# A change to a kernel

A Trainium2 kernel in Tile. Each change is traced through the code before it is run; then its result is given, and at the end why.

## The inputs

From the reference program:

~~~python
D_MODEL = 1024
BATCH = 1
SEQ = 512
DEPTH = 2
CTX_LEN = 256
GRID_W = 64
N_EVEN = (DEPTH + 1) // 2
N_ODD = DEPTH // 2
EPS = 1e-6
RET_HEADS = 4
RET_HEAD_DIM = D_MODEL // 8
RET_W = RET_HEADS * RET_HEAD_DIM
RET_CHUNK = 128
ROPE_BASE = 10000.0
ROPE_PAIRS = (RET_HEAD_DIM // 8, 3 * RET_HEAD_DIM // 16, 3 * RET_HEAD_DIM // 16)
CONV_CH = D_MODEL // 2
CONV_K = 31
EVEN_IN = 4 * RET_W + 2 * CONV_CH
EVEN_MIX = RET_W + CONV_CH
POOL_CH = D_MODEL // 2
POOL_WINDOWS = (2, 4, 8, 16)
POOL_GROUPS = len(POOL_WINDOWS)
POOL_GC = POOL_CH // POOL_GROUPS
SG_CH = D_MODEL // 2
SG_GROUPS = 4
SG_GC = SG_CH // SG_GROUPS
SG_CHUNK = 128
ODD_IN = POOL_CH + 2 * SG_CH
ODD_MIX = POOL_CH + SG_CH
D_FF = ((8 * D_MODEL // 3 + 255) // 256) * 256
kernel_name = 'hybrid_retention_conformer_pool_gmlp_prefix_dit'
_first_inputs = setup_inputs
_narrow_inputs = setup_inputs
~~~

The reference program's inputs, by name, type and shape:

~~~text
x: float32 [1, 512, 1024]
c: float32 [1, 1024]
ctx: float32 [1, 256, 1024]
c_ctx: float32 [1024]
ada_w: float32 [2, 1024, 6144]
ada_b: float32 [2, 6144]
norm_w: float32 [2, 2, 1024]
even_w_in: float32 [1, 1024, 3072]
even_w_out: float32 [1, 1024, 1024]
ret_decay_logit: float32 [1, 2, 4]
conv_dw_w: float32 [1, 31, 512]
conv_ln_w: float32 [1, 512]
conv_ln_b: float32 [1, 512]
odd_w_in: float32 [1, 1024, 1536]
odd_w_out: float32 [1, 1024, 1024]
pool_w: float32 [1, 4, 128, 128]
pool_scale: float32 [1, 512]
sg_ln_w: float32 [1, 512]
sg_ln_b: float32 [1, 512]
sg_w: float32 [1, 4, 128, 128]
sg_b: float32 [1, 4, 128]
ffn_w_gate: float32 [2, 1024, 2816]
ffn_w_up: float32 [2, 1024, 2816]
ffn_w_down: float32 [2, 2816, 1024]
final_norm_w: float32 [1024]
~~~

## The kernel

This version passes the check below. Parts that the changes do not touch are left out, as marked.

~~~python
from contextlib import ExitStack
import numpy as np
import concourse.bass as bass
import concourse.tile as tile
from concourse import mybir
from concourse._compat import with_exitstack
F32 = mybir.dt.float32
F32R = mybir.dt.float32r
BF16 = mybir.dt.bfloat16
AF = mybir.ActivationFunctionType
ALU = mybir.AluOpType
P = 128
D = 1024
KD = 8
T = 512
C = 256
NH = 4
CONV_K = 31
DFF = 2816
EPS = 1e-6
WINDOWS = (2, 4, 8, 16)
GRID_W = 64
# ... lines 23 to 29 stand in the diff
Q_AT = (5, 6, 6, 7)
Q_REST = (0.1, 0.1, 0.2, 0.2)
G_AT = (12.0, 17.0, 22.0, 27.0)
CTX_AT = (30.0, 34.0) + tuple(43.0 + 1.8 * i for i in range(8))
CSS_AT = 26.0
LW_AT = 42.0
# ... lines 36 to 40 left out
AR_BUFS = 3
ADA_AHEAD = 6
PUT_DMA = range(4, 8)
WAYS = ((19, None), (20, "slots"), (21, "slots"), (22, "f"), (23, None))
R0_AT = 4.0
PREP_D = ((0, 1), (0, 4), (1, 4))
N0 = 5
# ... lines 48 to 54 stand in the diff
PREPARED = 3
AT_ONCE = 4
LATE = 2
SIDE = 5
SIDE_FIRST = 1
SIDE_EACH = 2
# ... lines 61 to 70 stand in the diff
V_FIN = 128
V_CLW = 136
V_CLB = 140
V_PSC = 144
V_CW = 148
V_N = 272
K_ID = 0
K_EDGE = 128
K_LW = 154
# ... lines 80 to 86 left out
        lo = np.clip(t - left, 0, T - 1)
        hi = np.clip(t + right, 0, T - 1)
# ... lines 89 to 91 left out
def shape_constants():
# ... lines 93 to 106 left out
    def angles(ps, pr, pc):
        parts = []
        for q, n in zip((ps, pr, pc), PAIRS):
            freq = np.float32(10000.0) ** (-np.arange(n, dtype=np.float32) / np.float32(n))
            parts.append(q[:, None].astype(np.float32) * freq[None, :].astype(np.float32))
        return np.concatenate(parts, -1).astype(np.float32)
# ... lines 113 to 124 left out
class Plan:
    INTO = {"PE": 0.29, "DVE": 0.13, "ACT": 0.13, "POOL": 0.2, "DMA": 1.4}
    def __init__(self):
        self.on = False
        self.inside = False
        self.agenda = []
        self.filler = []
        self.lead = 0.3
        self.table = None
        self.before = {}
    def begin(self):
        self.on = True
# ... lines 137 to 141 left out
        self.begun = set()
        self.pending = set()
        self.table = None
    def keys(self, ap):
        o = ap.offset % 1024
        return [(ap.name, b) for b in range(o // 128, (o + max(1, ap.free_size()) - 1) // 128 + 1)]
    def ready(self, *aps):
        return max((self.written.get(k, 0.0) for a in aps for k in self.keys(a)), default=0.0)
    def start(self, eng, ins, out=None):
        r = self.ready(*ins)
        if out is not None:
            r = max(r, self.read.get(self.before.get(out.name), 0.0))
        return max(self.free[eng], r + self.INTO[eng] if r else 0.0)
    def run(self, eng, us, ins, out):
        if not self.on:
            return
        at = self.start(eng, ins, out)
# ... lines 159 to 163 left out
        end = at + us
        self.free[eng] = end
        for k in self.keys(out):
            self.written[k] = end
        self.begun.add(out.name)
# ... lines 169 to 172 left out
        self.agenda.sort(key=lambda e: e[0])
# ... lines 174 to 209 left out
def trunk_kernel(ctx: ExitStack, tc: tile.TileContext, A, out: bass.AP):
    nc = tc.nc
    const = ctx.enter_context(tc.tile_pool(name="const", bufs=1))
    xres = ctx.enter_context(tc.tile_pool(name="xres", bufs=1))
    wraw = ctx.enter_context(tc.tile_pool(name="wraw", bufs=4))
    whl = ctx.enter_context(tc.tile_pool(name="whl", bufs=5))
# ... lines 216 to 218 left out
    banks = {"g": list(range(8))}
    held = [None] * 8
    cnt = [0]
    def nm(s):
        cnt[0] += 1
        return f"{s}{cnt[0]}"
    def slot(dt=F32, cols=T):
        return act.tile([P, cols], dt, name=nm("a"), tag="act")
# ... lines 227 to 230 left out
        plan.before[t.name], held[b] = held[b], t.name
        return t
    def by_use(bs):
        return sorted(bs, key=lambda b: plan.read.get(held[b], 1e9 if held[b] in plan.begun else 0.0))
# ... lines 235 to 241 left out
    gate = []
    def noted(op, fixed=0.06):
        def f(**kw):
            latest[0] = op(**kw).ins
            us = fixed + kw["in0"].free_size() / 945
            dve[0] += us
            plan.run("DVE", us, [v for n, v in kw.items() if hasattr(v, "free_size") and n != "out"], kw["out"])
        return f
    def pooled(op):
        def f(**kw):
            op(**kw)
            us = 0.35 if "in0" in kw and "in1" not in kw else 0.3 + 0.165 * kw["out"].free_size()
            plan.run("POOL", us, [v for n, v in kw.items() if hasattr(v, "free_size") and n != "out"], kw["out"])
        return f
    def ACT(**kw):
        last_act[0] = nc.scalar.activation(**kw).ins
        table = kw["func"] if kw["func"] in (AF.Exp, AF.Silu, AF.Gelu, AF.Sigmoid) else None
        more = [kw[n] for n in ("scale", "bias") if hasattr(kw.get(n), "free_size")]
        us = 0.1 + kw["in_"].free_size() / 1200 + 0.09 * len(more) + (1.3 if table and table != plan.table else 0.0)
        if plan.on:
            plan.table = table or plan.table
        plan.run("ACT", us, [kw["in_"]] + more, kw["out"])
# ... lines 264 to 270 left out
        nc.tensor.matmul(ps, L, R, start=start, stop=stop)
        plan.run("PE", us, (L, R), ps)
    def add_dma(out, in_):
        nc.gpsimd.dma_start(out=out, in_=in_, accum_op=ALU.add)
        if plan.on:
            plan.free["POOL"] = plan.start("POOL", (out, in_)) + 1.04
        plan.run("DMA", 0.1 + 4.2 * in_.free_size() / 1024, (out, in_), out)
    TT = noted(nc.vector.tensor_tensor)
# ... lines 279 to 282 left out
    vec = const.tile([P, V_N], F32, name="vec")
# ... lines 284 to 302 left out
    cbx = const.tile([P, D], F32, name="cbx")
    filler = []
    pace = {"rate": 0.0, "due": 0.0, "place": False, "lead": LEAD}
    def place(piece):
        at = latest[0]
# ... lines 308 to 314 left out
    def tick(us):
# ... lines 316 to 324 left out
        elif filler:
            pace["due"] += us * pace["rate"]
            while filler and pace["due"] >= filler[0][0]:
                cost, piece = filler.pop(0)
# ... lines 329 to 334 left out
        agenda.sort(key=lambda e: e[0])
# ... lines 336 to 338 left out
    def drain(keep=0):
        while len(filler) > keep:
            place(filler.pop(0)[1])
    def low_part(lo, src, hi, name):
        def steps():
            by_dma = name in DL
# ... lines 345 to 358 left out
    def split_w(raw, cols, name, pool=None):
        hi = (pool or whl).tile([P, 1024], F32R, name=nm("wh"), tag="wh")
        lo = (pool or whl).tile([P, 1024], F32R, name=nm("wl"), tag="wl")
# ... lines 362 to 364 left out
    def load_w(w, k0, kn, c0, cn, name=None):
        per = 1024 // cn
        res = []
        with tc.high_priority(offset=AHEAD):
            for a in range(0, kn, per):
                n = min(kn - a, per)
                raw = wraw.tile([P, 1024], F32, name=nm("raw"), tag="raw")
                r0 = (k0 + a) * P
                nc.sync.dma_start(out=raw[:, :n * cn].rearrange("p (k c) -> p k c", c=cn),
                                  in_=w[r0:r0 + n * P, c0:c0 + cn].rearrange("(k p) c -> p k c", p=P))
                with ExitStack() as behind:
                    for ins in gate:
                        behind.enter_context(tc.issue_after(ins))
                    hi, lo = split_w(raw[:, :n * cn], n * cn, name)
                for k in range(n):
                    s = slice(k * cn, (k + 1) * cn)
                    res.append((hi[:, s], lo[:, s]))
        return res
    extra = [None]
    def feeder(order):
        raw = []
        W = {o[3]: [] for o in order}
        todo = list(order)
        def fetch():
            if len(raw) < len(order):
                w, r0, c0 = order[len(raw)][:3]
                r = wraw.tile([P, 1024], F32, name=nm("raw"), tag="raw")
# ... lines 392 to 409 left out
        MM(ps, L, R, start=first, stop=last)
        tick(4 * R.shape[1] / 2400)
    def split(src, cols=T, name=None):
        hi = slot(F32R)
        lo = slot(F32R)
        ACT(out=hi[:, :cols], in_=src, func=AF.Copy)
        low_part(lo[:, :cols], src, hi[:, :cols], name)
        return hi[:, :cols], lo[:, :cols]
    def mm3(ps, L, R, first, last):
        (lh, ll), (rh, rl) = L, R
        MM(ps, lh, rl, start=first, stop=False)
        MM(ps, lh, rh, start=False, stop=False)
        MM(ps, ll, rh, start=False, stop=last)
# ... lines 423 to 425 left out
    def paired(tiles, operands, after=lambda k: None):
# ... lines 427 to 434 left out
    def gemm(w, kn, c0, ntile, rhs, evac, k0=0, name=None):
        cn = ntile * P
        per = 1024 // cn
        ps = [bank() for _ in range(ntile)]
        for ka in range(0, kn, per):
            kb = min(kn, ka + per)
            W = load_w(w, k0 + ka, kb - ka, c0, cn, name)
            for i in range(ntile):
                for k in range(ka, kb):
                    hi, lo = W[k - ka]
                    s = slice(i * P, (i + 1) * P)
                    mm3(ps[i], (hi[:, s], lo[:, s]), rhs[k], k == 0, k == kn - 1)
        for i in range(ntile):
            evac(i, ps[i])
    def gemm_acc(w, k0, kn, rhs, gate, name=None):
        for half in range(2):
            def ev(i, ps):
                d = half * 4 + i
                STT(out=xT[d], in0=ps, scalar=gate[:, d:d + 1], in1=xT[d], op0=ALU.mult, op1=ALU.add)
            gemm(w, kn, half * 512, 4, rhs, ev, k0, name)
    def rstd_diag(ss, mean_scale):
        n = ss.shape[1]
        nt = n // P
# ... lines 458 to 481 left out
        TT(out=sums[1], in0=sums[0], in1=sums[1], op=ALU.add)
        return sums[1]
    def norm_half(c, sums, scales, h, ready):
# ... lines 485 to 488 left out
        nt = n // P
# ... lines 490 to 493 left out
        TS(out=v, in0=p4[:, :nt], scalar1=1.0 / D, scalar2=EPS, op0=ALU.mult, op1=ALU.add)
# ... lines 495 to 497 left out
        a, s = scales()
# ... lines 499 to 505 left out
        def sub():
            k, kw = late.pop(0)
            STT(**kw)
            ready.append(k)
        for k in range(KD):
# ... lines 511 to 516 left out
            late.append((k, dict(out=lo, in0=t, scalar=s[:, k:k + 1], in1=hi.bitcast(F32),
                                 op0=ALU.add, op1=ALU.subtract)))
# ... lines 519 to 524 left out
        gate[:] = latest[0], last_act[0]
    def residuals(last, finish, prep=(), at_once=AT_ONCE, end=False):
# ... lines 527 to 529 left out
        def residual(d, i, ps, put, sums):
# ... lines 531 to 533 left out
            if end and (i, d) == (1, KD - 1):
# ... lines 535 to 543 left out
            if switch[0]:
                ACT(out=first, in_=q[:, :4], func=switch.pop())
                switch.append(None)
            if end and (i, d) == (1, KD - 2):
# ... lines 548 to 552 left out
            if sums:
                TT(out=q, in0=sums.pop(), in1=q, op=ALU.add)
# ... lines 555 to 558 left out
        for i, c in enumerate(HALVES):
            sums = []
            d = 0
            while d < KD:
                m = at_once if i == d == 0 else 1
                for j, (ps, put) in enumerate(last(range(d, d + m), c)):
                    plan.spawn(residual(d + j, i, ps, put, sums))
                    for _ in range(prep.count((i, d + j))):
# ... lines 567 to 570 left out
    def bridge(last, scales, head, prepare, prep, at_once=AT_ONCE):
        h = [(slot(F32R), slot(F32R)) for _ in range(KD)]
        ready = [[], []]
        prepare_next[0] = prepare
        residuals(last, lambda i, sums: norm_half(HALVES[i], sums, scales, h, ready[i]), prep, at_once)
        for i, c in enumerate(HALVES):
            for k in head(c, h):
                plan.until(lambda: k in ready[i])
        return h
    def put_of(d, ps, c, gate):
        return lambda: STT(out=xT[d][:, c], in0=ps, scalar=gate[:, d:d + 1], in1=xT[d][:, c],
                           op0=ALU.mult, op1=ALU.add)
    def last_of(W, rhs, gate):
        def last(ds, c):
            ps = [bank()[:, :256] for _ in ds]
            for k in range(4):
                for d, p in zip(ds, ps):
# ... lines 588 to 595 stand in the diff
            fetch()
        for _ in range(PREPARED):
            prepare()
        with tc.manual_schedule(engines=by_hand):
            banks.update(g=list(range(7)), m=[7])
            plan.begin()
            switch[0] = func
            h = bridge(last_of(W, rhs, gate), scales, lambda c, h: head(V, c, h), prepare, prep)
            end()
            plan.on = False
        banks.update(g=list(range(BANKS_G)), m=list(range(BANKS_G, 8)))
        return h
    def gate_half(W, sg):
        def head(c, h):
            ps = [bank() for _ in range(4)]
            late = LATE if c.start else 0
            for k in range(KD):
                yield k
                for i in range(4):
                    for j in range(k + 1) if i == 3 and k == late else (k,) if i < 3 or k > late else ():
                        mm3(ps[i][:, :256], cols_of(W[j], i), (h[j][0][:, c], h[j][1][:, c]), j == 0, j == KD - 1)
            for i in range(4):
                ACT(out=sg[i][:, c], in_=ps[i][:, :256], func=AF.Silu)
        return head
    def scale_vec(scale, l, i):
        a = const.tile([P, KD], F32, name=nm("av"))
        o = V_NORM + (2 * l + i) * 8
        STT(out=a, in0=scale, scalar=1.0, in1=vec[:, o:o + 8], op0=ALU.add, op1=ALU.mult)
        return a
    mods = {}
    araw = [None]
    def row_dot(raw, row, dst, last=True):
        STT(out=raw if last else dump, in0=raw, scalar=1.0, in1=row, op0=ALU.mult, op1=ALU.mult, accum_out=dst)
    def ada(l, m):
        acc = const.tile([P, KD], F32, name=nm("acc"))
        md = const.tile([P, KD], F32, name=nm("mod"))
        mods[(l, m)] = md
        def piece(d):
            def f():
                raw = araw[0].tile([P, D], F32, name=nm("ar"), tag="ar", bufs=AR_BUFS)
                r0 = m * D + d * P
                nc.sync.dma_start(out=raw, in_=A["ada_wT"][l, r0:r0 + P, :])
                row_dot(raw, cbx, acc[:, d:d + 1])
                if d == KD - 1:
                    o = V_ADAB + 48 * l + 8 * m
# ... lines 641 to 646 stand in the diff
        todo = [(m, d) for m in which for d in range(KD)]
        for m in which:
            mods[(0, m)] = const.tile([P, KD], F32, name=nm("mod"))
        def load():
            if len(raws) == len(todo):
                return
            m, d = todo[len(raws)]
            w = A["ada_wT"][0, m * D + d * P:m * D + (d + 1) * P, :]
            if len(raws) < n_ar:
                raw = araw[0].tile([P, D], F32, name=nm("ar"), tag="ar", bufs=AR_BUFS)
                nc.sync.dma_start(out=raw, in_=w)
                raws[(m, d)] = raw[:, :T], raw[:, T:]
            else:
                raws[(m, d)] = slot(), slot()
                for i, raw in enumerate(raws[(m, d)]):
                    nc.sync.dma_start(out=raw, in_=w[:, i * T:(i + 1) * T])
        def piece(m, d, i):
            def f():
                row_dot(raws[(m, d)][i], cbx[:, i * T:(i + 1) * T], accs[m][:, d, i:i + 1])
                if i:
                    load()
                if i and d == KD - 1:
                    acc = accs[m]
                    TT(out=mods[(0, m)], in0=acc[:, :, 0], in1=acc[:, :, 1], op=ALU.add)
                    o = V_ADAB + 8 * m
                    TT(out=mods[(0, m)], in0=mods[(0, m)], in1=vec[:, o:o + 8], op=ALU.add)
            return f
        return load, [(0.65, piece(m, d, i)) for m, d in todo for i in range(2)]
    def even_start(pool):
        w_in = A["even_w_in"]
        def load_ada(k):
            raws = []
            for m in range(2):
                if k < HOLD:
                    raw = pool.tile([P, D], F32, name=nm("ar"), tag="ar", bufs=START_BUFS)
                else:
                    raw = whl.tile([P, D], F32, name=nm("ar"), tag=("wh", "wl")[m])
                r0 = m * D + k * P
                nc.sync.dma_start(out=raw, in_=A["ada_wT"][0, r0:r0 + P, :])
                raws.append(raw)
            return raws
        crow = []
        for i in range(2):
            cr = pool.tile([P, D], F32, name=nm("ar"), tag="ar", bufs=START_BUFS)
            nc.gpsimd.dma_start(out=cr[0:1, :], in_=A["c2"][i:i + 1, :])
# ... lines 692 to 694 left out
        def load_wr(k):
            wr = wraw.tile([P, D], F32, name=nm("raw"), tag="raw")
            nc.sync.dma_start(out=wr, in_=w_in[k * P:(k + 1) * P, 2048:3072])
            wrs.append(wr)
        cacc = const.tile([P, 2, KD], F32, name="cacc")
        acol = const.tile([P, KD], F32, name="acol")
        xacc = const.tile([P, 2, KD], F32, name="xacc")
        adab = vec[:, V_ADAB:V_ADAB + 16].rearrange("p (m d) -> p m d", m=2)
        cbc = pool.tile([P, D], F32, name="cbc")
        hx = []
        def warm(n, rhs):
            ps = bank()
            for _ in range(n):
                MM(ps[:, :256], ones, rhs[:, :256], start=True, stop=True)
        def c_rows(i, cb):
            for j in range(2):
                s = slice(j * T, (j + 1) * T)
                ps = bank()
                MM(ps, ones[0:1, :], crow[i][0:1, s], start=True, stop=True)
                yield lambda s=s, ps=ps: ACT(out=cb[:, s], in_=ps, func=AF.Silu)
        def dots(k, m):
            row_dot(raws[k][m], cbx, xacc[:, m, k:k + 1], last=False)
        def cols(k):
            TT(out=xacc[:, :, k:k + 1], in0=xacc[:, :, k:k + 1], in1=adab[:, :, k:k + 1], op=ALU.add)
            STT(out=acol[:, k:k + 1], in0=xacc[:, 1, k:k + 1], scalar=1.0, in1=vec[:, V_NORM + k:V_NORM + k + 1],
                op0=ALU.add, op1=ALU.mult)
        def hi_of(src):
            hi = slot(F32R)
            ACT(out=hi, in_=src, func=AF.Copy)
            return hi
        def lo_of(src, hi):
            lo = slot(F32R)
            TT(out=lo, in0=src, in1=hi.bitcast(F32), op=ALU.subtract)
            return lo
        def ctx_dot(k, m):
            row_dot(raws[k][m], cbc, cacc[:, m, k:k + 1])
        Wq = []
        q_raw = []
        def q_load():
            wr = wraw.tile([P, 1024], F32, name=nm("raw"), tag="raw")
# ... lines 735 to 738 left out
        def q_split():
            n = len(Wq)
            Wq.append(split(q_raw[n // 2][:, n % 2 * T:(n % 2 + 1) * T], name='q'))
        raws.append(load_ada(0))
        nc.sync.dma_start(out=vec, in_=A["vec"])
        load_wr(0)
        lg = const.tile([P, 8], F32, name="lg")
        z1 = sm(8, "z1")
        TS(out=z1, in0=lgz, scalar1=-1.0, scalar2=None, op0=ALU.mult)
        TT(out=z1, in0=z1, in1=lgz, op=ALU.min)
# ... lines 749 to 751 left out
        for k in range(KD):
# ... lines 753 to 778 left out
            if k == 4:
                rows = list(c_rows(0, cbx))
        for f in rows:
            f()
        TT(out=sums[1], in0=sums[0], in1=sums[1], op=ALU.add)
# ... lines 784 to 791 left out
        rows = list(c_rows(1, cbc))
# ... lines 793 to 806 left out
        ps = [bank() for _ in range(8)]
        ps = ps[4:] + ps[:4]
        for k in range(KD):
# ... lines 810 to 813 left out
            else:
                W = [(wh[0], lo_of(wrs[k][:, :T], wh[0]))]
# ... lines 816 to 824 left out
            if k:
                W = [(wh[0], lo_of(wrs[k][:, :T], wh[0]))]
# ... lines 827 to 857 left out
        for _ in range(N0):
# ... lines 859 to 869 left out
    def even_mix(dpool, hx, us, ctx_cols, cacc, lg, nlg, Wq):
        araw[0] = dpool
# ... lines 872 to 876 left out
        order = [(w_in, 2 * b * P, c0, name, name) for c0, name in ((1536, "g"), (512, "k"), (1024, "v")) for b in range(4)]
# ... lines 878 to 882 left out
        W, fetch, prepare = feeder(order)
        for _ in range(2):
# ... lines 885 to 896 left out
        def tap(i, n):
            def f():
                j = order_j[n]
                wcol = cwc[:, i * CONV_K + j:i * CONV_K + j + 1]
                o, src = span(j)
                if n == 0:
                    cv[i] = slot()
                    ACT(out=cv[i], in_=us[i], func=AF.Copy, scale=wcol)
                else:
                    STT(out=cv[i][:, o], in0=us[i][:, src], scalar=wcol, in1=cv[i][:, o], op0=ALU.mult, op1=ALU.add)
# ... lines 907 to 930 left out
        for n, piece in enumerate(late):
            taps.insert(LATE_STEP * n, piece)
        for n, piece in enumerate(ada(0, 2)):
# ... lines 934 to 964 left out
        for i, ps in paired(range(NH), lambda i, k: (cols_of(Wq[k], i), hx[k])):
            Q.append(rope(ps, T, rope_x[0], rope_x[1]))
        sg = []
# ... lines 968 to 971 left out
        ps = [bank() for _ in range(4)]
# ... lines 973 to 982 left out
        def state_decay():
            for lt in range(2):
                for d in range(2):
                    k0 = K_LW + 2 * lt + d
# ... lines 987 to 992 left out
        for i, ps in paired(range(NH), lambda i, k: (cols_of(W["k"][k], i), hx[k])):
            kx.append(rope(ps, T, rope_x[0], rope_x[1]))
        kc = []
        for j, ps in paired(range(2), lambda j, k: (cols_of(hc[k], j), W["k"][k]), lambda k: k < KD - 1 and after(k)):
# ... lines 997 to 1008 left out
        for j, ps in paired(range(2), lambda j, k: (cols_of(hc[k], j), W["v"][k])):
# ... lines 1010 to 1057 left out
        for j, ps in paired(range(4), lambda j, k: (cols_of(hx[k], j), W["v"][k]), freed):
# ... lines 1059 to 1161 left out
        def side_taps(n):
            for _ in range(min(n, len(side))):
                j = side.pop(0)
                o, src = span(j)
# ... lines 1166 to 1172 left out
        plan.filler = filler
        plan.begin()
        filler.append((0.0, lambda: plan.spawn(conv_norm())))
        load, dots = ada_ahead((3, 4), 3)
        for _ in range(ADA_AHEAD):
# ... lines 1178 to 1212 left out
        banks.update(g=by_use(range(5)), m=by_use([5, 6, 7])[::-1])
        ps = [bank() for _ in range(4)]
# ... lines 1215 to 1237 left out
        banks.update(g=by_use(range(7)), m=[7])
        a = []
        def scales():
            if not a:
                drain()
                a.append(scale_vec(mods[(0, 4)], 0, 1))
            return a[0], mods[(0, 3)]
        sg4 = [slot() for _ in range(4)]
        h = bridge(last, scales, gate_half(W["f"], sg4), prepare, PREP_D, 1)
        plan.on = False
        return h, sg4
    def v_half(V, c, h):
        tiles = range(c.start // P, c.stop // P)
        ps = [bank() for _ in tiles]
        v_banks.extend(ps)
        for k in range(KD):
            yield k
            for j, p in zip(tiles, ps):
                s = slice(j * P, (j + 1) * P)
# ... lines 1257 to 1259 left out
    def v_end():
        for ps in v_banks:
            v = slot()
            ACT(out=v, in_=ps, func=AF.Gelu)
            vn.append(v)
    def odd_layer(dpool, hx):
        w_in = A["odd_w_in"]
        bcr = [dpool.tile([P, T], F32, name=f"bc{i}") for i in range(3)]
        for i in range(3):
            nc.scalar.dma_start(out=bcr[i], in_=A["rows"][i:i + 1, :].partition_broadcast(P))
        sgw = dpool.tile([P, T], F32, name="sgw")
        nc.scalar.dma_start(out=sgw, in_=A["sg_wT"])
        plw = dpool.tile([P, T], F32, name="plw")
        nc.scalar.dma_start(out=plw.rearrange("p (g d) -> p g d", g=4),
                            in_=A["pool_w"].rearrange("g c d -> c g d"))
        for v in vn:
# ... lines 1276 to 1283 left out
            TS(out=v, in0=v, scalar1=mv[:, 0:1], scalar2=r[:, 0:1], op0=ALU.subtract, op1=ALU.mult)
# ... lines 1285 to 1287 left out
        pw = split(plw)
        pooled = []
        def ev_p(i, ps):
# ... lines 1291 to 1294 left out
            t = dpool.tile([P, n], F32, name=nm("pp"), tag="pp", bufs=2)
            nc.vector.memset(t[:, 0:PAD], 0.0)
            nc.vector.memset(t[:, PAD + T:], 0.0)
            ACT(out=t[:, PAD:PAD + T], in_=ps, func=AF.Copy)
            cur, span, ln = t, 1, n
            while span < w:
                nx = dpool.tile([P, n], F32, name=nm("pq"), tag="pq", bufs=2)
# ... lines 1302 to 1306 left out
            STT(out=m, in0=cur[:, o:o + T], scalar=1.0 / w, in1=t[:, PAD:PAD + T], op0=ALU.mult, op1=ALU.subtract)
            ko = K_EDGE + sum(x - 1 for x in WINDOWS[:i])
            for a0, n0, kk in ((0, left, ko), (T - right, right, ko + left)):
                if n0:
                    TT(out=m[:, a0:a0 + n0], in0=cur[:, o + a0:o + a0 + n0], in1=kst[:, kk:kk + n0], op=ALU.mult)
                    TT(out=m[:, a0:a0 + n0], in0=m[:, a0:a0 + n0], in1=t[:, PAD + a0:PAD + a0 + n0],
                       op=ALU.subtract)
            pooled.append(split(m))
        gemm(w_in, KD, 0, 4, hx, ev_p, name='op')
        u = []
        def ev_u(i, ps):
            t = slot()
            ACT(out=t, in_=ps, func=AF.Gelu)
            u.append(t)
        gemm(w_in, KD, 512, 4, hx, ev_u, name='ou')
        pool_cat = []
        for g in range(4):
            s = slice(g * P, (g + 1) * P)
# ... lines 1325 to 1327 left out
            ACT(out=t, in_=ps, func=AF.Copy, scale=vec[:, V_PSC + g:V_PSC + g + 1])
            pool_cat.append(split(t))
        sg_cat = []
        for g in range(4):
            ps = bank()
            for n in range(4):
                nc.tensor.matmul(ps[:, n * P:(n + 1) * P], vn[n][:, g * P:(g + 1) * P],
                                 sgw[:, g * P:(g + 1) * P], start=True, stop=True)
            t = slot()
            TT(out=t.rearrange("p (n q) -> p n q", n=4), in0=ps.rearrange("p (n q) -> p n q", n=4),
               in1=bcr[2][:, g * P:(g + 1) * P].unsqueeze(1).broadcast_to([P, 4, P]), op=ALU.add)
# ... lines 1339 to 1380 stand in the diff
            self.last.append(None)
            return len(self.loads) - 1
        def fetch(self):
            while len(self.raws) < len(self.loads):
                n = len(self.raws)
                if n >= self.RAWS and self.last[n - self.RAWS] >= len(self.made):
                    return
                key, w, r0, rows, c0, cn = self.loads[n]
                own = n % self.RAWS >= 4
                raw = (self.pool if own else wraw).tile([P, 1024], F32, name=nm("raw"), tag="rawx" if own else "raw",
                                                        **({"bufs": self.RAWS - 4} if own else {}))
# ... lines 1392 to 1398 stand in the diff
                self.last[u] = n
            self.preps.append((key, sums))
            return n
        def sums(self, n):
            while self.summed < min(n, len(self.preps)):
                f = self.preps[self.summed][1]
                self.summed += 1
                if f:
                    f()
        def ahead(self, n):
            while len(self.made) < min(n, len(self.preps)):
                self.sums(len(self.made) + 1)
# ... lines 1411 to 1426 stand in the diff
        n1, n2 = HALVES
        n = n1.stop
        B = {"11": [tuple(x[:, n1] for x in h[k]) for k in range(4)],
             "21": [tuple(x[:, n1] for x in h[4 + k]) for k in range(4)],
             "22": [tuple(x[:, n2] for x in h[4 + k]) for k in range(4)]}
        F = {}
        def quarter(name, j, c):
            def f():
                t = F[name] = pool.tile([P, 4 * n], F32, name=nm("gp"), tag="gp")
                for k in range(4):
                    hi, lo = h[4 * j + k]
                    TT(out=t[:, k * n:(k + 1) * n], in0=hi[:, c].bitcast(F32), in1=lo[:, c].bitcast(F32), op=ALU.add)
# ... lines 1439 to 1445 stand in the diff
            def g():
                B[name] = []
                for c in (slice(0, T), slice(T, 2 * T)):
                    hi, lo = split(F[f][:, c])
                    B[name] += [(hi[:, :n], lo[:, :n]), (hi[:, n:], lo[:, n:])]
            return g
# ... lines 1452 to 1454 left out
    class Gate:
        def __init__(self, pool, nt, later):
            self.np, self.later = nt // 2, later
            self.t = [pool.tile([P, 1024], F32, name=nm("gp"), tag="gp") for _ in range(2)]
# ... lines 1459 to 1462 left out
        def put(self, i, j, ps, sb=None):
            o = self.at(i, j)
            if sb is None:
                ACT(out=o, in_=self.view(ps), func=AF.Silu)
            else:
                TT(out=o, in0=self.view(ps), in1=self.view(sb), op=ALU.add)
                self.later.append(lambda: ACT(out=o, in_=o, func=AF.Silu))
    class Up:
        def __init__(self, gate):
            self.g = gate
        def put(self, i, j, ps, sb=None):
            o = self.g.at(i, j)
            if sb is not None:
                t = slot()[:, :sb.free_size()]
# ... lines 1477 to 1483 stand in the diff
        g5 = mods[(l, 5)]
# ... lines 1485 to 1490 stand in the diff
            per, cn = 8 // nt, nt * P
            for ka in range(0, kn, per):
                key = (w.name, w.offset, r0 + ka, c0)
                i = line.load(key, w, r0 + ka, per, c0, cn)
                m = line.prep(key, [i])
                def f(ka=ka, m=m):
                    if not ps:
                        ps.extend(bank() for _ in range(nt))
                    hi, lo = line.made[m]
                    for i in range(nt):
                        for k in range(ka, ka + per):
                            s = slice((k - ka) * cn + i * P, (k - ka) * cn + (i + 1) * P)
                            mm3(ps[i], (hi[:, s], lo[:, s]), rhs()[k], k == 0, k == kn - 1)
                steps.append((f, (lambda: [done(i, p) for i, p in enumerate(ps)]) if ka + per == kn else None))
        def down(f0, nt, G):
            for half in range(2):
                def put(i, ps, half=half):
                    d = half * 4 + i
                    STT(out=xT[d], in0=ps, scalar=g5[:, d:d + 1], in1=xT[d], op0=ALU.mult, op1=ALU.add)
                straight(wd, f0, nt, half * T, lambda: G, put)
        def seven(w, c0, nt, B, make):
            hw = nt // 2 * P
            cols = slice(0, nt // 2 * n)
            key = lambda x: (w.name, w.offset, c0, x)
            q = line.q
            load = {}
            for x, r0, cc in (("11", 0, c0), ("21", 0, c0 + hw), ("22", 4, c0 + hw), ("12", 4, c0)):
                load[x] = line.load(key(x), w, r0, 4, cc, hw)
            def s2():
                q[key("s1")] = combine(q[key("21")], q[key("22")], ALU.add)
                q[key("s2")] = combine(q[key("s1")], q[key("11")], ALU.subtract)
            def s3():
                q[key("s3")] = combine(q[key("11")], q[key("21")], ALU.subtract, q[key("21")])
            def s4():
                q[key("s4")] = combine(q[key("12")], q[key("s2")], ALU.subtract, q[key("12")])
            acc, tmp = {}, {}
            def product(to, a, b, fresh, after, uses=(), sums=None):
                m = line.prep(key(a), [load[x] for x in uses], sums)
                def f():
                    hi, lo = line.made[m]
                    if fresh:
                        acc[to] = bank()
                    for p in range(nt // 2):
                        for k in range(4):
                            s = slice(k * hw + p * P, k * hw + (p + 1) * P)
                            o = acc[to][:, p * n:(p + 1) * n]
                            rh, rl = B[b][k]
                            for j, (x, y) in enumerate(((hi, rl), (hi, rh), (lo, rh))):
                                nc.tensor.matmul(o, x[:, s], y, start=fresh and p == k == j == 0, stop=False,
                                                 skip_group_check=True)
                steps.append((f, lambda: after(acc[to][:, cols])))
            def first(ps):
                tmp["out"] = make()
                tmp["u"] = slot()[:, cols]
                ACT(out=tmp["u"], in_=ps, func=AF.Copy)
# ... lines 1546 to 1557 left out
        def rows_of(gate, G):
            def half(t):
                def f():
                    if gate().np == 1:
                        hi, lo = slot(F32R), slot(F32R)
                    else:
                        hi, lo = (pool.tile([P, 1024], F32R, name=nm("gp"), tag="gp") for _ in range(2))
                    for m in range(gate().np):
                        s = slice(m * T, (m + 1) * T)
                        ACT(out=hi[:, s], in_=gate().t[t][:, s], func=AF.Copy)
                        TT(out=lo[:, s], in0=gate().t[t][:, s], in1=hi[:, s].bitcast(F32), op=ALU.subtract)
                        G.append((hi[:, s], lo[:, s]))
# ... lines 1570 to 1572 left out
        def up(c0, sg, nt):
            G = []
            def ev_up(i, ps):
                t = sg[i]
                TT(out=t, in0=ps, in1=t, op=ALU.mult)
                G.append((slot(F32R), slot(F32R)))
                ACT(out=G[i][0], in_=t, func=AF.Copy)
                for j in range(max(0, i - 1), i + 1 if i == nt - 1 else i):
                    TT(out=G[j][1], in0=sg[j], in1=G[j][0].bitcast(F32), op=ALU.subtract)
            straight(wu, 0, KD, c0, lambda: h, ev_up, nt)
            return G
        def ev_gate(i, ps):
# ... lines 1585 to 1590 stand in the diff
        down(0, 4, G)
        f0, done = 6, (4, 2, up(4 * P, sg1, 2))
        for nt in SEVENS:
            gt = []
            def new(gt=gt, nt=nt):
                gt.append(Gate(pool, nt, later))
                return gt[0]
            seven(wg, f0 * P, nt, B, new)
            if done and f0 + nt < DFF // P:
                down(*done)
                done = None
            seven(wu, f0 * P, nt, B, lambda gt=gt: Up(gt[0]))
            G = []
            steps.append((None, lambda gt=gt, G=G: filler.extend(rows_of(lambda: gt[0], G))))
            if done:
                down(*done)
            done = f0, nt, G
            f0 += nt
        W = []
        for c0 in (0, T):
            for k in range(0, 4, 2):
                key = ("last", c0, k)
                W.append(line.prep(key, [line.load(key, wd, done[0] + k, 2, c0, T)]))
        with tc.manual_schedule(engines=by_hand):
            with tc.high_priority(offset=AHEAD), ExitStack() as behind:
                for ins in gate_of_h:
# ... lines 1617 to 1622 stand in the diff
                    after()
                    continue
                f()
                m += 1
                line.sums(m + DEPTH)
                todo, later[:] = later[:], []
                if after:
                    after()
                line.ahead(m + DEPTH)
                for g in todo:
                    g()
# ... lines 1634 to 1640 stand in the diff
        cut = [[(hi[:, s], lo[:, s]) for hi, lo in Wt[2 * c:2 * c + 2] for s in (slice(0, T), slice(T, 2 * T))] for c in range(2)]
        return end(cut, done[2], g5)
    by_hand |= {mybir.EngineType.DVE, mybir.EngineType.Activation, mybir.EngineType.PE}
    with ExitStack() as even:
        with tc.manual_schedule(engines=by_hand):
            with tc.tile_pool(name="start", bufs=1) as pool:
                begun = even_start(pool)
# ... lines 1648 to 1666 stand in the diff
        n = HALVES[0].stop
        def finish(i, sums):
            c = HALVES[i]
            p4 = [bank("m"), bank()]
            for m, q in enumerate(sums):
                yield [q]
# ... lines 1673 to 1676 left out
            for j in range(2):
                TS(out=v[:, j:j + 1], in0=p4[j][:, :1], scalar1=1.0 / D, scalar2=EPS, op0=ALU.mult, op1=ALU.add)
# ... lines 1679 to 1687 left out
            for k in range(0, KD, 2):
                o = slot()
                for d in range(2):
                    STT(out=o[:, n * d:n * (d + 1)], in0=xT[k + d][:, c],
                        scalar=vec[:, V_FIN + k + d:V_FIN + k + d + 1], in1=pb, op0=ALU.mult, op1=ALU.mult)
# ... lines 1693 to 1696 left out
                over.append(True)
        over = []
        with tc.manual_schedule(engines=by_hand):
            plan.begin()
            residuals(last_of(W, rhs, gate), finish, end=True)
            plan.until(lambda: over)
# ... lines 1703 to 1709 stand in the diff
    f = {n: np.asarray(a) for n, a in inputs.items()}
    cont = np.ascontiguousarray
    def cols(v):
        return v.reshape(-1, P).T
    vec = np.concatenate([
        cols(f["ada_b"]), cols(f["norm_w"]), cols(f["final_norm_w"]), cols(f["conv_ln_w"][0]),
# ... lines 1716 to 1719 left out
    arrays = {
        "xT": cont(f["x"][0].T),
        "ctxT": cont(f["ctx"][0].T),
        "vec": cont(vec),
        "kst": kst, "lin": lin, "rope": rope,
        "ret_decay_logit": cont(f["ret_decay_logit"][0].reshape(1, 8)),
        "rows": cont(np.stack([f["sg_ln_w"][0], f["sg_ln_b"][0], f["sg_b"][0].reshape(512)])),
# ... lines 1727 to 1729 left out
        "ada_wT": cont(f["ada_w"].transpose(0, 2, 1)),
        "even_w_in": cont(f["even_w_in"][0]),
        "even_w_out": cont(f["even_w_out"][0]),
        "odd_w_in": cont(f["odd_w_in"][0]),
        "odd_w_out": cont(f["odd_w_out"][0]),
        "ffn_w_gate": cont(f["ffn_w_gate"]),
        "ffn_w_up": cont(f["ffn_w_up"]),
        "ffn_w_down": cont(f["ffn_w_down"]),
    }
    nc = bacc.Bacc("TRN2", target_bir_lowering=False, num_devices=1)
    A = {n: nc.dram_tensor(f"in_{n}", a.shape, F32, kind="ExternalInput").ap() for n, a in arrays.items()}
    out = nc.dram_tensor("outT", (D, T), F32, kind="ExternalOutput").ap()
    with tile.TileContext(nc) as tc:
        trunk_kernel(tc, A, out)
    r = run_bass_kernel_spmd(nc, [{f"in_{n}": a for n, a in arrays.items()}], core_ids=[0])
    return cont(r.results[0]["outT"].T)[None]
~~~

## The check

Each version is built for the chip and then run in the instruction-level simulator with its race detector on. The run must end, and the outputs must be finite and agree with the reference within bounds. A version can fail by a data race, a semaphore race, a deadlock, NaN or inf, wrong values, a read of memory that it has not written, or a refusal by the build. The simulator fills memory that was never written with NaN and refuses most reads of bytes that still belong to an earlier tile. Tile gives a tile its slot at its first write; tiles of one tag take their slots in the order in which the code first writes them, while other ready work may be reordered; a deadlock over slots is found when the kernel is built.

## Change 1, to the kernel above

~~~diff
--- before.py
+++ after.py
@@ -23,7 +23,7 @@
 HALVES = (slice(0, 256), slice(256, 512))
 PAIRS = (16, 24, 24)
 AHEAD = 100
-ADA_RATE = 0.25
+ADA_RATE = 0.12
 START_BUFS = 6
 DL = ('q', 'k', 'v', 'r', 'c', 'f')
 LEAD = 2.0
@@ -48,7 +48,7 @@
 PREP = 0.6
 ADA_AT = 3
 BANKS_G = 6
-WAY_V = ("extra", "extra", None, None)
+WAY_V = ("slots", "slots", None, None)
 WAY_F = ("extra", None, "slots", None)
 PREP_V = ((1, 6),)
 PREP_F = ((1, 6),)
@@ -61,10 +61,11 @@
 SIDE_STEP = 3.5
 LATE_STEP = 2
 COLD = 3.0
-PIECES = (8, 6, 4, 4)
 SEVENS = (4, 4, 4, 4)
 GP_BUFS = 6
 DEPTH = 5
+SPARE = 2
+BY_DMA = 8
 FILLS = (0, 1, 1, 0, 1, 1, 1, 1, 2, 2, 2)
 V_ADAB = 0
 V_NORM = 96
@@ -588,8 +589,7 @@
                     mm3(p, cols_of(W[d // 4][k], d % 4), (rhs[k][0][:, c], rhs[k][1][:, c]), k == 0, k == 3)
             return [(p, put_of(d, p, c, gate)) for d, p in zip(ds, ps)]
         return last
-    def cross(w, k0, rhs, gate, name, order, scales, head, prep, func, end=lambda: None):
-        W = [load_w(w, k0, 4, c0, 512, name) for c0 in (0, 512)]
+    def cross(W, rhs, gate, order, scales, head, prep, func, end=lambda: None):
         drain()
         V, fetch, prepare = feeder(order)
         for _ in order:
@@ -641,6 +641,26 @@
                     TT(out=md, in0=acc, in1=vec[:, o:o + 8], op=ALU.add)
             return f
         return [(1.2, piece(d)) for d in range(KD)]
+    def ada_row(pool, which):
+        raw = pool.tile([P, D], F32, name=nm("ar"), tag="ar")
+        todo = [(l, m, d) for l, m in which for d in range(KD)]
+        accs = {}
+        for l, m in which:
+            accs[(l, m)] = const.tile([P, KD], F32, name=nm("acc"))
+            mods[(l, m)] = const.tile([P, KD], F32, name=nm("mod"))
+        def load(n):
+            if n < len(todo):
+                l, m, d = todo[n]
+                nc.sync.dma_start(out=raw, in_=A["ada_wT"][l, m * D + d * P:m * D + (d + 1) * P, :])
+        def piece(n, l, m, d):
+            def f():
+                row_dot(raw, cbx, accs[(l, m)][:, d:d + 1])
+                load(n + 1)
+                if d == KD - 1:
+                    o = V_ADAB + 48 * l + 8 * m
+                    TT(out=mods[(l, m)], in0=accs[(l, m)], in1=vec[:, o:o + 8], op=ALU.add)
+            return f
+        return lambda: load(0), [(1.2, piece(n, *t)) for n, t in enumerate(todo)]
     def ada_ahead(which, n_ar):
         accs = {m: const.tile([P, KD, 2], F32, name=nm("acc")) for m in which}
         raws = {}
@@ -1339,42 +1359,21 @@
             TT(out=t, in0=t, in1=u[g], op=ALU.mult)
             sg_cat.append(split(t))
         gemm_acc(A["odd_w_out"], 0, 4, pool_cat, mods[(1, 2)], 'oa')
+        drain()
         a = scale_vec(mods[(1, 4)], 1, 1)
         sg = [slot() for _ in range(4)]
         order = [(A["ffn_w_gate"][1], 2 * b * P, 0, "f", WAY_F[b]) for b in range(4)]
-        h = cross(A["odd_w_out"], 4, sg_cat, mods[(1, 2)], 'ol', order, lambda: (a, mods[(1, 3)]),
+        W = [load_w(A["odd_w_out"], 4, 4, c0, 512, 'ol') for c0 in (0, 512)]
+        h = cross(W, sg_cat, mods[(1, 2)], order, lambda: (a, mods[(1, 3)]),
                   lambda V, c, h: gate_half(V["f"], sg)(c, h), PREP_F, AF.Silu)
         return h, sg
-    def ffn(l, begun, end):
-        wg, wu, wd = A["ffn_w_gate"][l], A["ffn_w_up"][l], A["ffn_w_down"][l]
-        h, sg0 = begun
-        g5 = mods[(l, 5)]
-        f0 = 0
-        for nf in PIECES:
-            G = []
-            for fa in range(0, nf, 4):
-                nt = min(4, nf - fa)
-                c0 = (f0 + fa) * P
-                sg = sg0 if c0 == 0 else [slot() for _ in range(nt)]
-                def ev_gate(i, ps, c=slice(0, T)):
-                    ACT(out=sg[i][:, c], in_=ps, func=AF.Silu)
-                def ev_up(i, ps):
-                    TT(out=sg[i], in0=ps, in1=sg[i], op=ALU.mult)
-                    G.append(split(sg[i]))
-                if c0:
-                    gemm(wg, KD, c0, nt, h, ev_gate, name=f'g{l}')
-                gemm(wu, KD, c0, nt, h, ev_up, name=f'u{l}' if c0 else f'v{l}')
-            if f0 + nf < DFF // P:
-                gemm_acc(wd, f0, nf, G, g5, f'd{l}')
-            else:
-                return end(wd, f0, G, g5, f'l{l}')
-            f0 += nf
     class Line:
-        RAWS = 6
+        RAWS = 5
         def __init__(self, pool):
             self.pool = pool
             self.loads, self.last, self.raws = [], [], []
             self.preps, self.made, self.summed = [], [], 0
+            self.by_dma = set()
             self.q = {}
         def load(self, key, w, r0, rows, c0, cn):
             self.loads.append((key, w, r0, rows, c0, cn))
@@ -1392,7 +1391,7 @@
                 nc.sync.dma_start(out=raw[:, :rows * cn].rearrange("p (k c) -> p k c", c=cn),
                                   in_=w[r0 * P:(r0 + rows) * P, c0:c0 + cn].rearrange("(k p) c -> p k c", p=P))
                 self.raws.append(raw)
-                self.q[key] = [raw[:, x:x + T] for x in range(0, rows * cn, T)]
+                self.q[key] = [raw[:, :rows * cn]]
         def prep(self, key, uses, sums=None):
             n = len(self.preps)
             for u in uses:
@@ -1411,16 +1410,25 @@
                 src = self.q[self.preps[len(self.made)][0]]
                 hi = whl.tile([P, 1024], F32R, name=nm("wh"), tag="wh")
                 lo = whl.tile([P, 1024], F32R, name=nm("wl"), tag="wl")
-                for i, x in enumerate(src):
-                    ACT(out=hi[:, i * T:(i + 1) * T], in_=x, func=AF.Copy)
-                for i, x in enumerate(src):
-                    c = slice(i * T, (i + 1) * T)
-                    TT(out=lo[:, c], in0=x, in1=hi[:, c].bitcast(F32), op=ALU.subtract)
+                n = src[0].free_size()
+                parts = [(x, slice(i * n, (i + 1) * n)) for i, x in enumerate(src)]
+                for x, c in parts:
+                    ACT(out=hi[:, c], in_=x, func=AF.Copy)
+                for x, c in parts:
+                    if len(self.made) in self.by_dma:
+                        ACT(out=lo[:, c], in_=hi[:, c].bitcast(F32), func=AF.Copy, scale=-1.0)
+                        add_dma(lo[:, c].bitcast(F32), x)
+                    else:
+                        TT(out=lo[:, c], in0=x, in1=hi[:, c].bitcast(F32), op=ALU.subtract)
                 self.made.append((hi, lo))
                 self.fetch()
     def combine(a, b, op, out=None):
-        out = out or [slot() for _ in a]
-        for o, x, y in zip(out, a, b):
+        out = out or [slot() for _ in range(2)]
+        k = max(len(out), len(a), len(b))
+        def cut(t):
+            n = t[0].free_size() // (k // len(t))
+            return [x[:, i:i + n] for x in t for i in range(0, x.free_size(), n)]
+        for o, x, y in zip(cut(out), cut(a), cut(b)):
             TT(out=o, in0=x, in1=y, op=op)
         return out
     def blocks(h, pool):
@@ -1439,7 +1447,7 @@
             return f
         def sub(out, a, b):
             def f():
-                o, x, y = ([t[:, :T], t[:, T:]] for t in (F[out], F[a], F[b]))
+                o, x, y = ([F[t]] for t in (out, a, b))
                 combine(x, y, ALU.subtract, o)
             return f
         def both(name, f):
@@ -1477,7 +1485,7 @@
                 TT(out=t, in0=ps, in1=sb, op=ALU.add)
                 ps = t
             TT(out=o, in0=self.g.view(ps), in1=o, op=ALU.mult)
-    def ffn_seven(l, begun, end, pool):
+    def ffn(l, begun, end, pool, spare, by_dma):
         gate_of_h = list(gate)
         wg, wu, wd = A["ffn_w_gate"][l], A["ffn_w_up"][l], A["ffn_w_down"][l]
         h, sg0 = begun
@@ -1485,6 +1493,7 @@
         line = Line(pool)
         steps = []
         later, filler = [], []
+        start_spare, spare = spare
         n = HALVES[0].stop
         def straight(w, r0, kn, c0, rhs, done, nt=4):
             ps = []
@@ -1585,6 +1594,7 @@
             sg1.append(slot())
             ACT(out=sg1[i], in_=ps, func=AF.Silu)
         sg1 = []
+        line.by_dma.update(range(by_dma))
         filler.extend(made_of_h)
         G = up(0, sg0, 4)
         straight(wg, 0, KD, 4 * P, lambda: h, ev_gate, 2)
@@ -1617,6 +1627,7 @@
                     behind.enter_context(tc.issue_after(ins))
                 line.fetch()
                 line.ahead(DEPTH)
+            start_spare()
             m = 0
             for f, after in steps:
                 if f is None:
@@ -1634,7 +1645,9 @@
                 for _ in range(FILLS[m] if m < len(FILLS) else 1):
                     if filler:
                         filler.pop(0)()
-            for g in later + filler:
+                if spare and (m <= KD or m % SPARE == 0):
+                    spare.pop(0)[1]()
+            for g in later + filler + [f for _, f in spare]:
                 g()
         banks.update(g=list(range(BANKS_G)), m=list(range(BANKS_G, 8)))
         Wt = [line.made[i] for i in W]
@@ -1648,19 +1661,17 @@
             banks.update(g=[0, 1, 2, 3], m=[4, 5, 6, 7])
             begun = even_mix(even.enter_context(tc.tile_pool(name="even", bufs=1)), *begun)
     banks.update(g=list(range(BANKS_G)), m=list(range(BANKS_G, 8)))
-    with tc.tile_pool(name="ada", bufs=1) as pool, tc.tile_pool(name="more", bufs=2) as extra[0]:
-        araw[0] = pool
-        filler.extend(ada(0, 5))
-        for m in range(6):
-            filler.extend(ada(1, m))
-        pace["rate"] = ADA_RATE
-        pace["place"] = True
-        def to_odd(w, k0, rhs, gate, name):
-            drain()
-            a = scale_vec(mods[(1, 1)], 1, 0)
-            order = [(A["odd_w_in"], 2 * b * P, 1024, "v", WAY_V[b]) for b in range(4)]
-            return cross(w, k0, rhs, gate, name, order, lambda: (a, mods[(1, 0)]), v_half, PREP_V, AF.Gelu, v_end)
-        hx = ffn(0, begun, to_odd)
+    def to_odd(W, rhs, gate):
+        a = scale_vec(mods[(1, 1)], 1, 0)
+        order = [(A["odd_w_in"], 2 * b * P, 1024, "v", WAY_V[b]) for b in range(4)]
+        return cross(W, rhs, gate, order, lambda: (a, mods[(1, 0)]), v_half, PREP_V, AF.Gelu, v_end)
+    ar = ctx.enter_context(tc.tile_pool(name="ada", bufs=1))
+    banks.update(g=list(range(8)), m=list(range(BANKS_G, 8)))
+    with tc.tile_pool(name="gp", bufs=GP_BUFS) as pool:
+        hx = ffn(0, begun, to_odd, pool, ada_row(ar, [(0, 5)] + [(1, m) for m in range(4)]), BY_DMA)
+    start, filler[:] = ada_row(ar, [(1, 4)])
+    pace.update(rate=ADA_RATE, due=0.0, place=True)
+    start()
     with tc.tile_pool(name="odd", bufs=1) as pool, tc.tile_pool(name="one", bufs=1) as extra[0]:
         begun = odd_layer(pool, hx)
     def tail(W, rhs, gate):
@@ -1703,7 +1714,7 @@
             plan.on = False
     banks.update(g=list(range(8)), m=list(range(BANKS_G, 8)))
     with tc.tile_pool(name="gp", bufs=GP_BUFS) as pool:
-        ffn_seven(1, begun, tail, pool)
+        ffn(1, begun, tail, pool, ada_row(ar, [(1, 5)]), 0)
 def kernel(**inputs):
     import concourse.bacc as bacc
     from concourse.bass_utils import run_bass_kernel_spmd
~~~

### Trace

1. Hunks in order.
- Constants: `ADA_RATE` falls, `WAY_V` changes its ways, `PIECES` goes, and `SPARE = 2` and `BY_DMA = 8` come.
- `cross` takes ready weights `W` instead of loading them.
- `ada_row` is new. It uses one tile of tag `ar` in the pool `ada`, plus const tiles `acc` and `mod`.
- `odd_layer` drains first, loads its own `W` and calls `cross`.
- The old `ffn` is removed.
- `Line`: `RAWS` is 5, `by_dma` is added, and `q[key]` holds one whole view.
- `ahead`: the parts are cut by size, with a path through `add_dma`.
- `combine` cuts its operands to match, and `sub` now passes each tile as one whole view.
- `ffn_seven` becomes `ffn`, with `start_spare`, `spare` and `by_dma`. A spare piece is popped at the end of an iteration.
- Top level: layer 0 uses the new `ffn` with pool `gp`, banks `g` = 0 to 7, and `ada_row` for (0,5) and (1,0) to (1,3). (1,4) goes into the outer `filler`. Layer 1 gets (1,5).

2. `WAY_V` "slots" replaces "extra" for the first two blocks. During layer 0's end `extra[0]` is now None, since the pool "more" is gone. "slots" is already a way in `WAY_F`. The splitting code of `feeder` is left out, so nothing is claimed beyond that.

3. `cross` is called with `W` as pairs. `last_of` reads `W[d // 4][k]` and slices it with `cols_of(..., d % 4)`, so it wants two lists of four (hi, lo) pairs of 512 columns. In `ffn`, `cut` forms for c = 0 and 1 the pairs from `Wt[2c:2c+2]`, each split at T, which gives 4 pairs each. In `odd_layer`, `load_w(..., 4, 4, c0, 512)` gives per = 2 and two raw tiles of two pairs each, so 4. Shapes agree.

4. `ada_row` has one buffer for all rows. Piece n runs `row_dot(raw, cbx, ...)`, which reads `raw` and writes its product back into `raw`. Then `load(n + 1)` issues a DMA into the same tile. Can the DMA land under the dot? Both accesses are on one tile, so the dependency tracker orders the write after the dot, and the next dot after the DMA. `load(0)` comes from `start_spare()` or `start()`, ahead of piece 0. The two later `ar` tiles share one slot, and each earlier tile's last access is traced before the next tile's first write. For (1,4), `drain()` in `odd_layer` ends the pieces before `scale_vec(mods[(1, 4)], ...)`. No race here.

5. `Line` with `RAWS = 5`: n % 5 = 0..3 uses `wraw` (4 buffers), and n % 5 = 4 uses `rawx` with bufs = 1. `fetch` stops when `self.last[n - 5] >= len(self.made)`, so load 5 waits until the preparation using load 0 is made. Load 9 reuses `rawx` after load 4's last preparation. The sevens hold the four raws of a group; `last` is the largest prep index using each, and the printed guard still covers them.

6. `ahead`: for a straight load, `src` has one view of 1024 and n = 1024, giving one part 0:1024. For "s1", `combine` makes 2 slots of 512, a has one view of 1024, so k = 2. `cut(out)` has n = 512 // 1 = 512 and `cut(a)` has n = 1024 // 2 = 512, so two pieces each. For `sub`, each side has one 1024 view, so k is the larger of 2, 1, 1 only if `out` is absent; `out` is given, so k = 1. Widths match. The in-place uses `q[21]` and `q[12]` also match.

7. `by_dma` covers preps 0 to 7. ACT writes `lo = -hi`, then `add_dma(lo, x)` accumulates x in SBUF from the GpSimd queue, with float32 on both sides. The Trainium skill's DMA page allows accumulation on SWDGE only, and this is on `nc.gpsimd`. It also warns about other accesses during the accumulate. Here the ACT write and the matmul read are on the same tile and therefore ordered. x - hi is the right value.

8. The remaining question is who writes `mods[(0, 5)]` before `g5` is read. Formerly `filler.extend(ada(0, 5))` was queued on the outer filler. Now `g5 = mods[(l, 5)]` is an allocated const tile, written only by `TT(out=mods[(l, m)], ...)` when d == KD - 1, that is, in piece n = 7, the eighth pop.

9. Count the steps of layer 0. `up(0, sg0, 4)`: nt = 4, per = 2, kn = 8, so ka = 0, 2, 4, 6, steps 1 to 4. `straight(wg, 0, KD, 4 * P, ..., 2)`: per = 4, ka = 0, 4, steps 5 and 6. `down(0, 4, G)` half 0: default nt = 4, per = 2, kn = 4, ka = 0, 2, steps 7 and 8. `ka + per == kn` holds at ka = 2, so step 8 carries the `after` that calls `put(i, p)` for i = 0..3.

10. Run the loop. Trip 1: `f()`, m = 1, no `after`, then the pop of piece 0. Trip 4: m = 4, `after` runs `ev_up`, then piece 3. Trip 7: m = 7, then piece 6 (d = 6). Trip 8: `f()`, m = 8, then `if after: after()` emits `STT(out=xT[d], in0=ps, scalar=g5[:, d:d+1], ...)` for d = 0..3. Only below that stands `if spare and (m <= KD or m % SPARE == 0): spare.pop(0)[1]()`, which emits piece 7 and the `TT` writing `mods[(0, 5)]`.

11. Could something write that tile earlier? `start_spare()` is only `load(0)`. `line.sums`, `line.ahead`, `todo` and the local `filler` hold no spare pieces. `put` is not deferred into `later`. The lines from `m = 0` to the pop are all printed, and those between `straight(wg...)` and `down(0, 4, G)` too. The scheduler follows trace order on a tile, so the late `TT` becomes a write after a read. It cannot supply that read. The four scalars are therefore read from bytes of `mods[(0, 5)]` that nothing has written.

12. Layer 1 repeats it: `ada_row(ar, [(1, 5)])` has eight pieces, and its first `put` is again at m = 8 before the eighth pop. The (1,0) to (1,3) pieces number 32, popped on even m, with `[f for _, f in spare]` before `end` for any left. So `scale_vec(mods[(1, 1)], 1, 0)` is served in time.

13. Weighing: the hunks on shapes, slots and the accumulate show no fault in printed lines. The off-by-one between `after()` and the pop is certain on every schedule and is met in layer 0. The first symptom should be a read of unwritten memory in the const tile. A refusal or a slot wait over the tile with no earlier write is a lesser possibility, and NaN would only be its consequence. The forecast is failure by an unwritten read.

Verdict before the run: it reads memory that it has not written, or goes out of bounds (chance of passing: 5 in 100).

### Result

The version deadlocked.

~~~text
DeadlockException: Deadlock detected!
Tile ar1088_6462 (needed by I-6465, InstDMACopy from kernel.py::654) is waiting for a slot of tag 'ar' of pool 'ada' (bufs=1); all of that tag's slots are held by ar554_2908.
Tile raw626_3058 (needed by I-3059, InstDMACopy from kernel.py::1391) is waiting for a slot of tag 'rawx' of pool 'gp' (bufs=1); all of that tag's slots are held by raw599_2997.
Tile wh603_3005 (needed by I-3007, InstActivation from kernel.py::258) is waiting for a slot of tag 'wh' of pool 'whl' (bufs=5); all of that tag's slots are held by wh588_2973, wh591_2980, wh594_2987, wh597_2993, wh600_2999.
Tile raw605_3009 (needed by I-3010, InstDMACopy from kernel.py::1391) is waiting for a slot of tag 'raw' of pool 'wraw' (bufs=4); all of that tag's slots are held by raw590_2978, raw593_2985, raw596_2991, raw602_3003.
If the tiles on a line above must be live at the same time, raise bufs= for their tag or give some of them another tag.
  line 1753, in kernel: with tile.TileContext(nc) as tc:
~~~

## Trying a fix

Four tags are out of slots. In `ahead`, the added `n = src[0].free_size()` overwrites the parameter `n` with 1024, so `line.ahead(DEPTH)` prepares every entry instead of 5 before a step emits its matmuls. The tile numbers agree: `wh588` to `wh600` are preparations 6 to 10, and `wh603` is the next, with no step between them. Their readers come later on an in-order PE, behind preparations that need those slots. Waits for `raw605`, `raw626` and finally `ar1088` follow. The repair must keep the limit, so the width gets its own name; more buffers would leave the limit broken. Separately, trace steps 10 and 12 hold: trip 8 reads `g5` before piece 7 writes it, in both layers. The spare pop therefore moves ahead of `after()`.

~~~diff
--- before.py
+++ after.py
@@ -1411,6 +1411,6 @@
                 hi = whl.tile([P, 1024], F32R, name=nm("wh"), tag="wh")
                 lo = whl.tile([P, 1024], F32R, name=nm("wl"), tag="wl")
-                n = src[0].free_size()
-                parts = [(x, slice(i * n, (i + 1) * n)) for i, x in enumerate(src)]
+                width = src[0].free_size()
+                parts = [(x, slice(i * width, (i + 1) * width)) for i, x in enumerate(src)]
                 for x, c in parts:
                     ACT(out=hi[:, c], in_=x, func=AF.Copy)
@@ -1638,4 +1638,6 @@
                 line.sums(m + DEPTH)
                 todo, later[:] = later[:], []
+                if spare and (m <= KD or m % SPARE == 0):
+                    spare.pop(0)[1]()
                 if after:
                     after()
@@ -1646,6 +1648,4 @@
                     if filler:
                         filler.pop(0)()
-                if spare and (m <= KD or m % SPARE == 0):
-                    spare.pop(0)[1]()
             for g in later + filler + [f for _, f in spare]:
                 g()
~~~

`ahead` again stops at `m + DEPTH`, so five `wh` and five `wl` tiles are live and each new one follows the matmuls that free the oldest. At trip 8 the eighth piece writes `mods[(l, 5)]` before the four `put` calls read it. The moved pop adds no tile: its dot waits for a load issued on the previous trip. Remaining risks are left-out lines of the fillers and another fault hidden by the deadlock, so a pass is likely but not certain. Chance of passing: 85 in 100.

The patched version passed the check.

The patched version passed the check and was not run on a chip. It cures the slot deadlock, and the local's rename gives up nothing; the moved pop was not tested alone. "Their readers come later on an in-order PE, behind preparations" misplaces the wait: preparations 6 to 9 feed `down`, whose matmuls need `G` from ACT and DVE. "Issued on the previous trip" fails for trip 1 and, after trip 8, for the alternate-trip pops.

## Why change 1 failed

A loop bound holds only while its name does: `while len(self.made) < min(n, len(self.preps))` rereads `n` before each preparation. Before the change the body bound `i`, `x` and `c` but never `n`, which kept `ahead` five preparations beyond the steps already emitted.

The edge that closes the ring runs through `G`. `ev_up` makes `G` on DVE and ACT, and under `manual_schedule` those operations stand behind the surplus preparations, which need the very tiles that the `down` matmuls must release. The slot rule agrees with that order: first writes of a tag keep code order.

The second fault has its own rule: in straight-line code that Tile orders, a read traced before the only write of a tile cannot get its value from it. `after()` must therefore come below the eighth pop.

On a chip. The build stops while the instructions are being ordered, so no program exists and nothing reaches a chip.

The trace in hindsight. Step 6 was wrong. It wrote down "`src` has one view of 1024 and n = 1024" for `ahead` and checked only the slice widths. It took `n` for a fresh name, although the printed header is `def ahead(self, n):`. Step 5 described the `fetch` guard rightly but did not run `ahead`. Step 10 ran the trips without the `line.ahead(DEPTH)` that stands before them. Step 13 was wrong that the hunks on shapes and slots show no fault in printed lines, and so it forecast the wrong failure.

The fault of steps 8 to 12 stands in the printed code, but the build stopped before any run, so its symptom was never seen. The patched version lacks it: the pop stands before `after()`, so eight pieces precede trip 8's `put` calls in both layers.

To carry over. When a change adds a local inside a loop of a helper, check whether its name is already a parameter or other variable that the loop condition rereads. Then run the second test with the new value and compare the number of tiles made ahead with the tag's buffers. A larger number deadlocks only where the release of a slot waits behind work that needs that slot.
